# A change to a kernel

A Trainium2 kernel in Tile for eight cores. Each change is traced through the code before it is run; then its result is given, and at the end why.

## The inputs

From the reference program:

~~~python
D_MODEL = 2048
BATCH = 1
SEQ = 256
DEPTH = 1
DN_HEADS = 16
DN_DK = 128
DN_DV = 128
DN_CONV = 4
DN_CHUNK = 64
DN_QK = DN_HEADS * DN_DK
DN_V = DN_HEADS * DN_DV
DA_HEADS = 16
DA_HEAD_DIM = 64
DA_V_DIM = 2 * DA_HEAD_DIM
DA_QK = DA_HEADS * 2 * DA_HEAD_DIM
DA_V = DA_HEADS * DA_V_DIM
Q_BLOCK = 128
D_FF = -(-8 * D_MODEL // (3 * 256)) * 256
DEEPNORM_ALPHA = (2 * DEPTH) ** 0.25
DEEPNORM_BETA = (8 * DEPTH) ** -0.25
LN_EPS = 1e-5
RMS_EPS = 1e-6
IN_SIZES = (DN_QK, DN_QK, DN_V, DN_V, DN_HEADS, DN_HEADS, DA_QK, DA_QK, DA_V, D_MODEL, D_MODEL)
D_IN = sum(IN_SIZES)
kernel_name = 'hybrid_gdn_diffattn_alibi_deepnorm'
_drawn_inputs = setup_float32
def setup_float32(seed: int = 0) -> dict:
    key = jax.random.key(0)
    ks = jax.random.split(key, 16)
    f32 = jnp.float32
    bounds = _partition_bounds()
    def dense(k, shape, fan_in, gain=1.0):
        return jax.random.normal(k, shape, f32) * (gain * fan_in ** -0.5)
    col_scale = np.ones((D_IN,), np.float32)
    col_scale[bounds[2]:bounds[3]] = DEEPNORM_BETA
    col_scale[bounds[8]:bounds[9]] = DEEPNORM_BETA
    x = jax.random.normal(ks[0], (BATCH, SEQ, D_MODEL), f32)
    w_in = dense(ks[1], (DEPTH, D_MODEL, D_IN), D_MODEL) * jnp.asarray(col_scale)
    conv_w = dense(ks[2], (DEPTH, DN_CONV, 2 * DN_QK + DN_V), DN_CONV)
    a_log = jnp.log(jax.random.uniform(ks[3], (DEPTH, DN_HEADS), f32, 1.0, 16.0))
    dt = jnp.exp(jax.random.uniform(ks[4], (DEPTH, DN_HEADS), f32, math.log(1e-3), math.log(1e-1)))
    dt_bias = dt + jnp.log(-jnp.expm1(-dt))
    dn_norm_w = 1.0 + 0.02 * jax.random.normal(ks[5], (DEPTH, DN_DV), f32)
    da_lambda = 0.1 * jax.random.normal(ks[6], (DEPTH, 4, DA_HEAD_DIM), f32)
    da_norm_w = 1.0 + 0.02 * jax.random.normal(ks[7], (DEPTH, DA_V_DIM), f32)
    w_branch_a = dense(ks[8], (DEPTH, DN_V, D_MODEL), DN_V, DEEPNORM_BETA)
    w_branch_b = dense(ks[9], (DEPTH, DA_V, D_MODEL), DA_V, DEEPNORM_BETA)
    w_out = dense(ks[10], (DEPTH, D_MODEL, D_MODEL), D_MODEL, DEEPNORM_BETA)
    ln_g = 1.0 + 0.02 * jax.random.normal(ks[11], (DEPTH, 2, D_MODEL), f32)
    ln_b = 0.02 * jax.random.normal(ks[12], (DEPTH, 2, D_MODEL), f32)
    w_gate = dense(ks[13], (DEPTH, D_MODEL, D_FF), D_MODEL, DEEPNORM_BETA)
    w_up = dense(ks[14], (DEPTH, D_MODEL, D_FF), D_MODEL, DEEPNORM_BETA)
    w_down = dense(ks[15], (DEPTH, D_FF, D_MODEL), D_FF, DEEPNORM_BETA)
    return {'x': x, 'w_in': w_in, 'conv_w': conv_w, 'a_log': a_log, 'dt_bias': dt_bias,
            'dn_norm_w': dn_norm_w, 'da_lambda': da_lambda, 'da_norm_w': da_norm_w,
            'w_branch_a': w_branch_a, 'w_branch_b': w_branch_b, 'w_out': w_out,
            'ln_g': ln_g, 'ln_b': ln_b, 'w_gate': w_gate, 'w_up': w_up, 'w_down': w_down}
def setup_float32(seed=0):
    import zlib
    import numpy as np
    out = dict(_drawn_inputs(seed))
    spreads = {}
    factors = {'a_log': 3.048, 'dn_norm_w': 8.0, 'da_lambda': 3.354, 'da_norm_w': 8.0}
    for name, (base, spread) in spreads.items():
        noise = np.random.default_rng([zlib.crc32(name.encode()), seed]).standard_normal(out[name].shape)
        drawn = base * np.exp(spread * noise) if base else spread * noise
        out[name] = __import__('jax').numpy.asarray(drawn.astype(out[name].dtype))
    for name, factor in factors.items():
        out[name] = (out[name] * factor).astype(out[name].dtype)
    return out
def setup_inputs():
    return {k: jnp.asarray(v).astype(jnp.bfloat16) for k, v in setup_float32(0).items()}
~~~

## The kernel

This version passes the check below. Parts that the changes do not touch are left out, as marked.

~~~python
import ml_dtypes
import numpy as np
import concourse.bass as bass
from concourse import mybir
F32 = mybir.dt.float32
BF = mybir.dt.bfloat16
AF = mybir.ActivationFunctionType
OP = mybir.AluOpType
AX = mybir.AxisListType
ALPHA = 2.0 ** 0.25
RMS_EPS = 1e-6
LN_EPS = 1e-5
SQS = (128 * RMS_EPS * 2.0 ** 13) ** 0.5
SYNC = mybir.DependencyInfo(mybir.DependencyClass.Sync, mybir.DependencyReason.DATA)
ALL = ("core_a", "core_b", "hbm")
DQ, DK, DV, DZ, DB, DA_, AQ, AK, AV, GA, GB = (
    0, 2048, 4096, 6144, 8192, 8208, 8224, 10272, 12320, 14368, 16416)
def input_shard_spec():
    return {
        "a_log": (None, ALL),
        "dt_bias": (None, ALL),
        "w_branch_a": (None, None, ALL),
        "w_branch_b": (None, None, ALL),
        "w_out": (None, None, ALL),
        "w_gate": (None, None, ALL),
        "w_up": (None, None, ALL),
        "w_down": (None, ALL, None),
    }
def _consts():
    i = np.arange(128)
    same = (i[:, None] // 64) == (i[None, :] // 64)
    le = i[:, None] <= i[None, :]
    c = {}
    c["ident"] = np.eye(128)
    c["sup"] = (i[:, None] > i[None, :]) & same
    c["tri"] = le & same
    c["tri64"] = (i[:, None] % 64) <= np.arange(64)[None, :]
    c["id64"] = (i[:, None] % 64) == np.arange(64)[None, :]
    c["big"] = np.where((i[:, None] % 64) > np.arange(64)[None, :], 1e30, 0.0)
    c["ones"] = np.ones((128, 128))
    c["onesi"] = np.full((128, 1), 1.0 / 128)
    c["oneq"] = np.full((128, 1), 2.0 ** -13)
    sel = np.zeros((128, 32))
    sel[i, i % 16] = 0.5
    c["sel"] = sel
    c["ch"] = np.stack([i < 64, i >= 64], 1)
    off, parts, n = {}, [], 0
    for k, v in c.items():
        off[k] = (n, v.shape[1])
        parts.append(v.astype(np.float32))
        n += v.shape[1]
    bfp = np.concatenate(parts, 1).astype(ml_dtypes.bfloat16)
    k = np.arange(256)
    dist = (128 + i)[:, None] - k[None, :]
    base = np.where(dist >= 0, -dist, -1e30).astype(np.float32)
    m4 = ((i[:, None] % 32) == (i[None, :] % 32)).astype(np.float32) * 0.25
    fp = np.concatenate([base, m4], 1).astype(np.float32)
    h = np.arange(1, 17, dtype=np.float64)
    slopes = (2.0 ** (-8.0 * h / 16)).astype(np.float32).reshape(8, 2)
    return off, bfp, fp, slopes
class Plan:
    def __init__(self):
        self.free = {"P": 0.0, "V": 0.0, "S": 0.0, "G": 0.0}
        self.ev, self.chains, self.cur, self.held = {}, [], None, {}
    def add(self, pri, gen, scope=None):
        self.chains.append({"pri": pri, "gen": gen, "t": 0.0, "last": None, "ev": [], "lock": None, "scope": scope})
    def op(self, eng, cost):
        c = self.cur
        if c is None:
            return
        start = max(self.free[eng], c["t"] + (0.2 if c["last"] not in (None, eng) else 0.0))
        self.free[eng] = c["t"] = start + cost
        c["last"] = eng
    def done(self, name, lag=0.0):
        self.ev[name] = (self.cur["t"] if self.cur else 0.0) + lag
    def side(self):
        return _Side(self)
    def release(self, name):
        self.held[name] -= 1
    def ready(self, c):
        if any(e not in self.ev for e in c["ev"]):
            return None
        if c["lock"] and self.held.get(c["lock"][0], 0) >= c["lock"][1]:
            return None
        t = c["t"] + (0.2 if c["last"] not in (None, "P") else 0.0)
        return max([t] + [self.ev[e] for e in c["ev"]])
# ... lines 87 to 127 left out
    def __init__(self, plan):
        self.p = plan
    def __enter__(self):
        self.save = (self.p.cur["t"], self.p.cur["last"])
    def __exit__(self, *a):
        self.p.cur["t"], self.p.cur["last"] = self.save
class Eng:
    def __init__(self, real, key, plan):
        self._a = (real, key, plan)
    def __getattr__(self, name):
        real, key, plan = self._a
# ... lines 139 to 163 left out
def kernel(tc, ins, outs):
    nc = tc.nc
    plan = Plan()
    V, S, G, T = (Eng(e, k, plan) for e, k in ((nc.vector, "V"), (nc.scalar, "S"), (nc.gpsimd, "G"), (nc.tensor, "P")))
# ... lines 168 to 170 left out
    sl_d = nc.inline_tensor(slopes, name="sl_tab")
    pidv = nc.vector.partition_id()
    ET = mybir.EngineType
    with tc.sbuf_pool(name="sb", bufs=1) as sb, tc.psum_pool(name="ps", bufs=1) as pp:
        def t_(name, shape, dt=BF, tag=None, bufs=1):
            if tag is None:
                return sb.tile(shape, dt, name=name)
            return sb.tile(shape, dt, name=name, tag=tag, bufs=bufs)
        def d_(name, shape, dt=BF, tag=None, bufs=1):
            if tag is None:
                return dnp.tile(shape, dt, name=name)
            return dnp.tile(shape, dt, name=name, tag=tag, bufs=bufs)
        late = []
        def l_(name, shape, dt=BF, tag=None, bufs=1):
            if tag is None:
                return late[0].tile(shape, dt, name=name)
            return late[0].tile(shape, dt, name=name, tag=tag, bufs=bufs)
        cnt = [0]
        def ps(tag, shape, dt=F32):
            cnt[0] += 1
            return pp.tile(shape, dt, name=f"{tag}_{cnt[0]}", tag=tag, bufs={"acc": 2, "op": 2, "dn": 4}[tag])
        og = [[t_(f"og{b}{t}", [128, 16, 128]) for t in range(2)] for b in range(2)]
        mg = [t_(f"mg{t}", [128, 16, 128]) for t in range(2)]
        yg = og[0]
        sg = [t_(f"sg{t}", [128, 8, 2], F32) for t in range(2)]
        dg = [a[:].rearrange("p a b -> p (a b)") for a in og[1]]
        fg = [a[:].rearrange("p (j a) b -> p j (a b)", j=4) for a in mg]
        groups = [list(range(8))]
        shared = [a[:] for a in (*og[0], *og[1], *mg, *sg)]
        clock = [1.2]
        loads = []
        def ld(out, in_, us, name=None, eng=None, gap=0):
            d = (eng or nc.sync).dma_start(out=out, in_=in_)
            if gap and len(loads) >= gap:
                tc.add_manual_dep(d.ins, loads[-gap].ins.name, SYNC, reason="pace weight loads")
            loads.append(d)
            clock[0] += us
            if name:
                plan.ev[name] = clock[0] + 2.1
        cb = t_("cb", list(bfp.shape))
        C = {k: cb[:, o:o + n] for k, (o, n) in off.items()}
        dn_scope = tc.sbuf_pool(name="dnp", bufs=1)
        dnp = dn_scope.__enter__()
        xr = dnp.tile([128, 2, 2048], BF, name="xr", tag="x8", bufs=1)
        xv = ins["x"][0].rearrange("(t p) c -> p t c", p=128)
        win = ins["w_in"][0].rearrange("(k p) c -> p k c", p=128)
        wqkv = t_("wqkv", [128, 3, 16, 256], tag="W1")
        wmid = {"k": wqkv[:, 0], "v": wqkv[:, 1], "q": wqkv[:, 2]}
        ald = t_("ald", [128, 4])
        ld(cb[:, 0:128], cb_d[:, 0:128], 0.2, eng=nc.scalar)
        ld(ald[:, 0:2], ins["a_log"][0, :].partition_broadcast(128), 0.05)
        ld(ald[:, 2:4], ins["dt_bias"][0, :].partition_broadcast(128), 0.05)
        for j in range(4):
            ld(xr[:, :, 512 * j:512 * j + 512], xv[:, :, 512 * j:512 * j + 512], 0.8, f"x{j}", nc.sync if j % 2 else nc.scalar)
        pid = nc.sync.partition_id()
        def wcol(o):
            return bass.ds(pid * 256 + o, 256)
        wba = t_("wba", [128, 16, 32])
        cw4 = t_("cw4", [4, 3, 256])
        nhalf = t_("nhalf", [128, 4], F32)
# ... lines 231 to 233 left out
        cf = t_("cf", list(fp.shape), F32)
# ... lines 235 to 238 left out
        wda = t_("wda", [128, 3, 16, 256], tag="W2")
        for i_, nm in enumerate(("aq", "ak", "av")):
            wmid[nm] = wda[:, i_]
        for nm in ("z", "ga", "gb"):
            wmid[nm] = t_("w" + nm, [128, 16, 256])
        for nm, o, q in (("k", DK, 4), ("v", DV, 4), ("aq", AQ, 4), ("ak", AK, 2), ("q", DQ, 4), ("z", DZ, 2), ("av", AV, 2), ("ga", GA, 2), ("gb", GB, 2)):
            for j in range(q):
                ks = slice(16 // q * j, 16 // q * (j + 1))
                ld(wmid[nm][:, ks, :], win[:, ks, wcol(o)], 3.18 / q, f"w{nm}{j}")
            if nm == "k":
                ld(wba[:], win[:, :, DB:DB + 32], 0.9, "wba")
                ld(cb[:, 128:], cb_d[:, 128:], 0.5, "cb")
            if nm == "aq":
                ld(cf[:], cf_d[:, :], 0.6)
                ld(slp[:], sl_d[bass.ds(pid, 1), :].partition_broadcast(128), 0.05, "cf")
                ld(nw[:, 0:1], ins["dn_norm_w"][0, :].unsqueeze(1), 0.05)
                ld(nw[:, 1:2], ins["da_norm_w"][0, :].unsqueeze(1), 0.05)
                ld(lmb[:], ins["da_lambda"][0].rearrange("a d -> d a"), 0.1)
                ld(lnr[0:16, :], ins["ln_g"][0, 0, :].rearrange("(k p) -> k p", p=128), 0.02)
                ld(lnr[16:32, :], ins["ln_b"][0, 0, :].rearrange("(k p) -> k p", p=128), 0.02, "small")
        for nm in ("w_branch_a", "w_branch_b", "w_out"):
            w = wmid[nm] = t_(nm, [128, 16, 256])
            v = ins[nm][0].rearrange("(k p) c -> p k c", p=128)
            for j in range(2):
                ks = slice(8 * j, 8 * j + 8)
                ld(w[:, ks, :], v[:, ks, :], 1.59, f"{nm}{j}", gap=3)
        lg = t_("lg", [128, 512])
        lb = t_("lb", [128, 512])
        with tc.collective(replica_groups=groups, shared_outs=shared, sems=16) as cc, \
                tc.manual_schedule(engines={ET.PE, ET.DVE, ET.Activation, ET.Pool}):
            sem = iter(cc.sems)
            def gather(name, dst, src, pattern, how="repeat", us=3.4):
                s = next(sem)
                inc = cc.remote_dma_broadcast_einops(dst, src, remote_sem=s, **{how: pattern})
                cc.wait_inc(s, inc, acquire=[dst])
                plan.done(name, us)
            xT = t_("xT", [128, 16, 256])
            xown = t_("xown", [128, 2, 256], F32)
            U = [slice(0, 64), slice(64, 128)]
# ... lines 278 to 280 left out
            dg_ = d_("dgc", [128, 6, 4, 128])
            sil = d_("sil", [128, 6, 256])
            QKD = d_("QKD", [128, 4, 128])
            hbs = {nm: d_(f"hb{nm}", [128, 2, 260]) for nm in "qkv"}
            for nm in "kvq":
                G.memset(hbs[nm][:, :, 0:4], 0.0)
            G.memset(QKD[:], 0.0)
            S.activation(ea[:, 0:2], ald[:, 0:2], AF.Exp)
            S.activation(ea[:, 2:4], ea[:, 0:2], AF.Softplus)
            warm = d_("warm", [128, 512])
            V.memset(warm[:], 0.0)
            wps_ = ps("dn", [128, 512])
            for _ in range(7):
                T.matmul(wps_[:], warm[:, 0:128], warm[:], start=True, stop=True)
            def setup():
                for j in range(4):
                    yield f"x{j}"
                    for kk in range(2):
                        p = ps("dn", [128, 2, 2, 128], BF)
                        for a in range(2):
                            k = 4 * j + 2 * kk + a
                            for t in range(2):
                                T.transpose(p[:, a, t, :], xr[:, t, 128 * k:128 * k + 128], C["ident"])
                        k = 4 * j + 2 * kk
                        with plan.side():
                            (V.tensor_copy if kk else S.copy)(xT[:, k:k + 2, :].rearrange("p a (t f) -> p a t f", t=2), p[:])
                            plan.done(f"xT{j}")
                plan.done("xT", 0.7)
            def convw():
                yield ["cw4", "xT0"]
                cwp = ps("dn", [128, 6, 4], BF)
                for s_ in range(3):
                    for h in range(2):
                        T.transpose(cwp[:, 2 * s_ + h, :], cw4[:, s_, 128 * h:128 * h + 128], C["ident"][0:4, 0:4])
                V.tensor_copy(cw[:], cwp[:])
                yield "xT"
                V.tensor_scalar(xown[:], xT[:, bass.ds(pidv * 2, 2), :], ALPHA, None, OP.mult)
                for s_ in (1, 2, 0):
                    for h in range(2):
                        i_ = 2 * s_ + h
                        V.tensor_tensor(dg_[:, i_], C["ident"].unsqueeze(1).to_broadcast([128, 4, 128]), cw[:, i_, :].unsqueeze(2).to_broadcast([128, 4, 128]), OP.mult)
                    plan.done(f"dgc{s_}")
                    if s_ == 1:
# ... lines 324 to 326 left out
                        plan.done("w4", 0.2)
            def block(nm, p, rows, evs, ts_=slice(0, 256)):
                w = wmid[nm]
                n = 0
                per = len(evs)
                for k0 in range(0, 16, 16 // per):
                    yield evs[k0 * per // 16]
                    for k in range(k0, k0 + 16 // per):
                        for h in range(2):
                            T.matmul(p[:, h, :], w[:, k, 128 * h:128 * h + 128], rows[:, k, ts_], start=(k == 0 and h == 0), stop=(k == 15), skip_group_check=True)
                            n += 1
                            if n % (4 if p.shape[2] == 128 else 2) == 0 and n < 32:
                                yield None
# ... lines 340 to 353 left out
                cp_ = ps("dn", [128, 2, 256])
# ... lines 355 to 368 left out
            EGB = d_("EGB", [128, 2, 4, 64])
            def decay():
                yield ["w4", "xT"]
                bap = ps("dn", [128, 2, 4])
# ... lines 373 to 394 left out
                dtp = ps("dn", [128, 4, 64])
# ... lines 396 to 398 left out
                    T.matmul(dtp[U[u]], C["ident"][U[u], U[u]], C["big"][U[u]].unsqueeze(1).to_broadcast([64, 4, 64]), start=False, stop=True, skip_group_check=True, tile_position=(64 * u, 64 * u))
# ... lines 400 to 403 left out
                gsp = ps("dn", [128, 16])
# ... lines 405 to 410 left out
            def decayq():
                yield ["silq", "egs"]
                gbp = [ps("dn", [128, 4, 64]) for u in range(2)]
                for u in range(2):
                    for i_ in range(2):
                        T.matmul(gbp[u][:], C["ones"][U[u], :], Rhl[U[u], i_], start=i_ == 0, stop=i_ == 1, tile_position=(64 * u, 0))
                for u in range(2):
                    S.activation(EGB[:, u], gbp[u][:], AF.Exp, scale=-1.0)
                plan.done("EGB")
            def kslice(h, n):
                return sil[:, 2 + h, 64 * n:64 * n + 64]
            def tile8(fn):
                for b in range(4):
                    for u in range(2):
                        fn(b, U[u], u)
            def prod(l_, r_):
                p = ps("dn", [128, 4, 64])
                tile8(lambda b, q, u: T.matmul(p[q, b, :], l_[q, b, :], r_[q, b, :], start=b == 0, stop=True, skip_group_check=True, tile_position=(64 * u, 64 * u)))
                return p
            ks_ = d_("ks_", [128, 3, 4], F32)
# ... lines 431 to 433 left out
            kt = d_("kt", [128, 4, 128])
            vt = d_("vt", [128, 4, 128])
            wT = d_("wT", [128, 2, 4, 64])
            xvn = d_("xvn", [128, 4, 128], F32)
            vn = d_("vn", [128, 4, 128])
            bias = d_("bias", [128, 2, 256], F32)
            Sst = [None] + [d_(f"S{n}", [128, 2, 128]) for n in (1, 2, 3)]
            def delta():
                yield ["silk", "DTs"]
                sqk = d_("sqk", [128, 2, 256])
                S.activation(sqk[:], sil[:, 2:4, :], AF.Square)
                yield None
                ksp = ps("dn", [128, 4])
                for t in range(2):
                    for h in range(2):
                        T.matmul(ksp[:, 2 * t + h:2 * t + h + 1], sqk[:, h, 128 * t:128 * t + 128], C["ones"][:, 0:1], start=(t + h == 0), stop=True, skip_group_check=True)
                kkp = ps("dn", [128, 4, 64])
                for t in range(2):
                    for h in range(2):
                        for u in range(2):
                            kk = kslice(h, 2 * t + u)
                            T.matmul(kkp[U[u], 2 * t + h, :], kk, kk, start=(t + h == 0), stop=True, skip_group_check=True, tile_position=(0, 64 * u))
                V.tensor_scalar(ks_[:, 0, :], ksp[:], 4 * RMS_EPS, None, OP.add)
                V.reciprocal(kab[:], ks_[:, 0, :])
                V.tensor_tensor(kab[:], kab[:], nbeta[:].rearrange("p t h -> p (t h)"), OP.mult)
                DTb = d_("DTb", [128, 4, 64])
                V.tensor_tensor(DTb[:], DTs[:], kab[:].unsqueeze(2).to_broadcast([128, 4, 64]), OP.mult)
                NT = d_("NT0", [128, 4, 64], tag="NT", bufs=2)
                V.tensor_tensor(NT[:], kkp[:], DTb[:], OP.mult)
                with plan.side():
                    V.tensor_scalar(hbr[:], kab[:], -0.5, None, OP.mult)
                    G.tensor_tensor(out=ks_[:, 1, :], in0=ks_[:, 0, :], in1=nhalf[:], op=OP.pow)
                    G.tensor_tensor(ks_[:, 2, :], ks_[:, 0, :], ks_[:, 1, :], OP.mult)
                    plan.done("rk")
                yield None
                npp = ps("dn", [128, 4, 64], BF)
                tile8(lambda b, q, u: T.transpose(npp[q, b, :], NT[q, b, :], C["ident"][q, q], tile_position=(64 * u, 64 * u)))
                N = d_("N0", [128, 4, 64], tag="N", bufs=3)
                S.copy(N[:], npp[:])
                XT = d_("XT0", [128, 4, 64], tag="XT", bufs=2)
# ... lines 474 to 476 left out
                for lv in range(1, 7):
# ... lines 478 to 483 left out
                    if lv < 6:
                        N = d_(f"N{lv}", [128, 4, 64], tag="N", bufs=3)
                        with plan.side():
                            S.copy(N[:], n2[:])
                        if lv < 5:
                            NT = d_(f"NT{lv}", [128, 4, 64], tag="NT", bufs=2)
                            V.tensor_copy(NT[:], n2t[:])
                    if lv > 1:
# ... lines 492 to 497 left out
                        XT = XTn
                    yield None
                yield ["kg", "vt"]
                up = ps("dn", [128, 4, 128])
# ... lines 502 to 504 left out
                    wp = ps("dn", [128, 4, 64])
# ... lines 506 to 519 left out
                        wsp = ps("dn", [128, 2, 128])
# ... lines 521 to 528 left out
                        sp_ = ps("dn", [128, 2, 128])
# ... lines 530 to 540 left out
                kp = ps("dn", [128, 4, 128], BF)
# ... lines 542 to 553 left out
            def vtok():
                yield ["silv", "rk"]
                vp = ps("dn", [128, 4, 128], BF)
                for t in range(2):
                    for h in range(2):
                        T.transpose(vp[:, 2 * t + h, :], sil[:, 4 + h, 128 * t:128 * t + 128], C["ident"])
                for b in range(4):
                    S.activation(vt[:, b, :], vp[:, b, :], AF.Copy, scale=ks_[:, 2, b:b + 1])
                plan.done("vt")
# ... lines 563 to 568 left out
                qkp = ps("dn", [128, 4, 64])
# ... lines 570 to 609 left out
            def gate(nm, t):
                yield [f"w{nm}0", "xT"]
                yield ("acc", 2)
                ts_ = slice(128 * t, 128 * t + 128)
                p = ps("acc", [128, 2, 128])
                yield from block(nm, p, xT, [f"w{nm}0", f"w{nm}1"], ts_)
                o = gates[nm]
                if nm == "z":
                    tt = d_(f"tz{t}", [128, 2, 128])
                    S.activation(tt[:], p[:], AF.Tanh, scale=0.5)
                    V.scalar_tensor_tensor(o[:, :, ts_], tt[:], 1.0, p[:], OP.add, OP.mult)
                else:
                    S.activation(o[:, :, ts_], p[:], AF.Tanh, scale=0.5)
                plan.release("acc")
                plan.done(f"{nm}{t}_")
# ... lines 625 to 638 left out
                lnp = ps("dn", [128, 32], BF)
# ... lines 640 to 642 left out
                lmp = ps("dn", [128, 2])
# ... lines 644 to 653 left out
                mp = ps("dn", [128, 2])
# ... lines 655 to 664 left out
                    V.tensor_scalar(dd[:, h, :], C["ident"], rc[:, 1, h:h + 1], None, OP.mult)
                yield None
                rp = ps("dn", [128, 2, 128])
# ... lines 668 to 677 left out
            def dn_out(t):
                yield [f"vn{2 * t + 1}", f"S{2 * t + 1}", "qd", f"z{t}_", "small_"]
                yield ("op", 2)
                op_ = ps("op", [128, 2, 128])
                for h in range(2):
                    T.matmul(op_[:, h, :], vn[:, 2 * t + h, :], QKD[:, 2 * t + h, :], start=(h == 0), stop=False, skip_group_check=True)
                    for n in (2 * t, 2 * t + 1):
                        if n == 0:
                            continue
                        o = 64 * (n % 2)
                        T.matmul(op_[:, h, o:o + 64], Sst[n][:, h, :], qd[:, h, 64 * n:64 * n + 64], start=False, stop=True, skip_group_check=True)
                yield from rms(op_, 0, t)
            def diff(t):
# ... lines 691 to 694 left out
                    def x8v(*shape):
                        n = int(np.prod(shape))
                        v = x8[:, pos[0]:pos[0] + n]
                        pos[0] += n
                        return v.rearrange("p (a b c) -> p a b c" if len(shape) == 3 else "p (a b) -> p a b", **dict(zip("abc", shape)))
# ... lines 700 to 703 left out
                W = 128 * (t + 1)
# ... lines 705 to 707 left out
                    sc = ps("dn", [128, 2, W])
# ... lines 709 to 728 left out
                ptp = ps("dn", [128, 2, t + 1, 128], BF)
# ... lines 730 to 742 left out
            def load_ab():
                yield "mainq"
                wA = sb.tile([128, 2, 16, 384], BF, name="wA", tag="W1", bufs=1)
                gv, uv = (ins[nm][0].rearrange("(k p) c -> p k c", p=128) for nm in ("w_gate", "w_up"))
                qs_ = [slice(4 * q, 4 * q + 4) for q in range(4)]
                for ks in qs_:
                    ld(wA[:, 0, ks, :], gv[:, ks, 0:384], 1.2, gap=3)
                    ld(wA[:, 1, ks, :], uv[:, ks, 0:384], 1.2, gap=3)
                yield "av"
                wB = sb.tile([128, 16, 640], BF, name="wB", tag="W2", bufs=1)
                for ks in qs_:
                    ld(wB[:, ks, 0:320], gv[:, ks, 384:704], 1.0, gap=2)
                    ld(wB[:, ks, 384:640], uv[:, ks, 384:640], 0.8, gap=2)
                for ks in (slice(0, 8), slice(8, 16)):
                    ld(wB[:, ks, 320:384], uv[:, ks, 640:704], 0.73, gap=2)
                wAB.extend((wA, wB))
                plan.done("wAB")
            def open_late():
                dn_scope.__exit__(None, None, None)
                scope = tc.sbuf_pool(name="late", bufs=1, reuse_waits="tile")
                late.append(scope.__enter__())
                late.append(scope)
                wd = l_("wd", [128, 6, 2048])
                late.append(wd)
                V.memset(wd[64:128, 5, :], 0.0)
                for t in range(2):
                    hT = l_(f"hT{t}", [128, 6, 128])
                    V.memset(hT[64:128, 5, :], 0.0)
                    hTs.append(hT)
                    xs = l_(f"xs{t}", [128, 16, 32])
                    V.memset(xs[:, :, 16:32], 0.0)
                    xss.append(xs)
                    xns.append(l_(f"xn{t}", [128, 16, 128]))
                plan.ev["late"] = max(plan.free.values())
            def load_wd():
                yield ["late", "sent_y0"]
                wd = late[2]
                first = len(loads)
                for j in range(6):
                    n = 128 if j < 5 else 64
                    for o in (0, 1024):
                        ld(wd[0:n, j, o:o + 1024], ins["w_down"][0][128 * j:128 * j + n, o:o + 1024], 0.8, gap=2)
                for d in loads[first:first + 2]:
                    tc.add_manual_dep(d.ins, trig["y0"].ins.name, SYNC, reason="exchange first")
                for j in range(4):
                    ld(lg[32 * j:32 * j + 32, :], ins["ln_g"][0, 1, 512 * j:512 * j + 512].partition_broadcast(32), 0.1, gap=2)
                    ld(lb[32 * j:32 * j + 32, :], ins["ln_b"][0, 1, 512 * j:512 * j + 512].partition_broadcast(32), 0.1, gap=2)
                plan.done("wd", 14.0)
            trig = {}
            hTs, xss, xns = [], [], []
            def merge(t):
                ts_ = slice(128 * t, 128 * t + 128)
                mm = [None, None]
                order = ((1, "w_branch_b", tgb, "gb"), (0, "w_branch_a", tga, "ga"))
                for br, nm, tg, gn in order:
                    yield [f"og{br}{t}", f"{gn}{t}_"]
                    yield ("acc", 2)
                    p = ps("acc", [128, 2, 128])
                    yield from block(nm, p, og[br][t], [f"{nm}0", f"{nm}1"], slice(0, 128))
                    m_ = t_(f"m{br}{t}", [128, 2, 128], F32, tag="mm", bufs=4)
                    V.scalar_tensor_tensor(m_[:], tg[:, :, ts_], 1.0, p[:], OP.add, OP.mult)
                    plan.release("acc")
                    mm[br] = m_
                mb = t_(f"mb{t}", [128, 2, 128], tag="mb", bufs=2)
                V.tensor_tensor(mb[:], mm[0][:], mm[1][:], OP.add)
                gather(f"mg{t}", mg[t][:], mb[:], "R p h f -> S p (R h) f")
                yield f"mg{t}"
                yield ("acc", 2)
                p = ps("acc", [128, 2, 128])
                yield from block("w_out", p, mg[t], ["w_out0", "w_out1"], slice(0, 128))
                yb = t_(f"yb{t}", [128, 2, 128], tag="yb", bufs=2)
                V.scalar_tensor_tensor(yb[:], p[:], 0.5, xown[:, :, ts_], OP.mult, OP.add)
                plan.release("acc")
                s1 = next(sem)
                inc = cc.remote_dma_broadcast_einops(yg[t][:], yb[:], remote_sem=s1, repeat="R p h f -> S p (R h) f")
                plan.done(f"yy{t}", 3.4)
                trig[f"y{t}"] = cc.last_trigger
                plan.done(f"sent_y{t}")
                ysq = t_(f"ysq{t}", [128, 2, 128], tag="ysq", bufs=1)
                S.activation(ysq[:], yb[:], AF.Square)
                yield None
                stp = ps("dn", [128, 2])
                for i_, src in enumerate((yb, ysq)):
                    for c in range(2):
                        T.matmul(stp[:, i_:i_ + 1], src[:, c, :], C["ones"][:, 0:1], start=(i_ == 0 and c == 0), stop=c == 1, skip_group_check=True)
                st = t_(f"st{t}", [128, 2], F32)
                V.tensor_scalar(st[:], stp[:], 1.0 / 2048, None, OP.mult)
                inc += cc.remote_dma_broadcast_einops(sg[t][:], st[:], remote_sem=s1, repeat="R p s -> S p R s")
                cc.wait_inc(s1, inc, acquire=[yg[t][:], sg[t][:]])
                plan.done(f"y{t}", 2.2)
            def ln1(t):
                yield [f"y{t}", f"yy{t}", "late"]
                mv = l_(f"mv{t}", [128, 4], F32)
                V.tensor_reduce(mv[:, 0:2], sg[t][:].rearrange("p r s -> p s r"), AX.X, OP.add)
                dd = l_(f"dd{t}", [128, 2, 128])
                V.scalar_tensor_tensor(mv[:, 2:3], mv[:, 0:1], mv[:, 0:1], mv[:, 1:2], OP.mult, OP.subtract)
                V.tensor_scalar(mv[:, 2:3], mv[:, 2:3], -1.0, LN_EPS, OP.mult, OP.add)
                V.tensor_scalar(dd[:, 0, :], C["ident"], mv[:, 0:1], None, OP.mult)
                G.tensor_tensor(out=mv[:, 3:4], in0=mv[:, 2:3], in1=nhalf[:, 0:1], op=OP.pow)
                yield None
                V.tensor_scalar(dd[:, 1, :], C["ident"], mv[:, 3:4], None, OP.mult)
                yield None
                bp = ps("dn", [128, 2, 128])
                T.matmul(bp[:], C["ones"], dd[:], start=True, stop=True)
                bc = l_(f"bc{t}", [128, 2, 128])
                S.copy(bc[:], bp[:])
                xn = xns[t]
                for q in range(4):
                    if q:
                        yield None
                    qs = slice(4 * q, 4 * q + 4)
                    yv = yg[t][:, qs, :]
                    V.tensor_tensor(yv, yv, bc[:, 0:1, :].to_broadcast([128, 4, 128]), OP.subtract)
                    V.tensor_tensor(yv, yv, bc[:, 1:2, :].to_broadcast([128, 4, 128]), OP.mult)
                    for k in range(4 * q, 4 * q + 4):
                        with plan.side():
                            if k % 4 == 1:
                                V.tensor_scalar(xn[:, k, :], yg[t][:, k, :], lnc[:, k:k + 1], lnc[:, 16 + k:17 + k], OP.mult, OP.add)
                            elif k % 4 == 2:
                                G.tensor_scalar(xn[:, k, :], yg[t][:, k, :], lnc[:, k:k + 1], lnc[:, 16 + k:17 + k], OP.mult, OP.add)
                            else:
                                S.activation(xn[:, k, :], yg[t][:, k, :], AF.Identity, bias=lnc[:, 16 + k:17 + k], scale=lnc[:, k:k + 1])
                    plan.done(f"xn{t}{q}", 0.8)
                plan.cur["t"] += 1.0
                yield None
                V.tensor_scalar(xss[t][:, :, 0:16], xn[:, :, bass.ds(pidv * 16, 16)], ALPHA, None, OP.mult)
            def ffn(t):
                yield [f"xn{t}0", "wAB"]
                wA, wB = wAB
                xn = xns[t]
                hT = hTs[t]
                for cp in range(3):
                    tag = ("op", "acc")[cp % 2]
                    yield (tag, 2)
                    p = ps(tag, [128, 2, 2, 128])
                    order = [(ci, i_, k) for ci in range(2) for i_ in range(1 if cp == 2 and ci else 2) for k in range(16)]
                    if cp == 0:
                        order.sort(key=lambda e: e[2])
                    for n, (ci, i_, k) in enumerate(order):
                        if cp == 0 and n % 16 == 0:
                            yield f"xn{t}{n // 16}"
                        c = 2 * cp + ci
                        if c < 3:
                            lw = wA[:, i_, k, 128 * c:128 * c + 128]
                        elif c < 5:
                            lw = wB[:, k, 384 * i_ + 128 * c - 384:384 * i_ + 128 * c - 256]
                        else:
                            lw = wB[:, k, 256:384]
                        T.matmul(p[:, ci, i_, :], lw, xn[:, k, :], start=n == 0, stop=k == 15, skip_group_check=True)
                        if n % 4 == 3 and n + 1 < len(order):
                            yield None
                    tt = l_(f"ft{t}{cp}", [128, 2, 128], tag="ft", bufs=2)
                    gg = l_(f"fgg{t}{cp}", [128, 2, 128], F32, tag="fgg", bufs=2)
                    S.activation(tt[:], p[:, :, 0, :], AF.Tanh, scale=0.5)
                    V.scalar_tensor_tensor(gg[:], tt[:], 1.0, p[:, :, 0, :], OP.add, OP.mult)
                    if cp < 2:
                        V.tensor_tensor(hT[:, 2 * cp:2 * cp + 2, :], gg[:], p[:, :, 1, :], OP.mult)
                    else:
                        V.tensor_tensor(hT[:, 4, :], gg[:, 0, :], p[:, 0, 1, :], OP.mult)
                        V.tensor_tensor(hT[0:64, 5, :], gg[0:64, 1, :], p[64:128, 1, 0, :], OP.mult)
                    plan.release(tag)
                    if cp < 2:
                        plan.cur["t"] = plan.free["P"]
                plan.done(f"h{t}")
            def down(t):
                yield [f"h{t}", "wd"]
                ds_ = l_(f"ds{t}", [128, 2048])
                wd = late[2]
                for j in range(4):
                    p = ps("dn", [128, 512])
                    for c in range(6):
                        T.matmul(p[:], hTs[t][:, c, :], wd[:, c, 512 * j:512 * j + 512], start=c == 0, stop=c == 5)
                        if c % 2 == 1 and c < 5:
                            plan.cur["t"] = plan.free["P"]
                    o = 512 * j
                    with plan.side():
                        S.copy(ds_[:, o:o + 256], p[:, 0:256])
                    with plan.side():
                        V.tensor_copy(ds_[:, o + 256:o + 512], p[:, 256:512])
                        if j % 2:
                            hs = slice(1024 * (j // 2), 1024 * (j // 2) + 1024)
                            gather(f"dg{t}{j // 2}", dg[t][:, hs], ds_[:, hs], "R (S p) f -> S (R p) f", "rearrange", 2.8)
                    yield None
            def final(t):
                yield f"h{t}" if t else "dg00"
                yield ("op", 2)
                fp_ = ps("op", [128, 512])
                xs = xss[t]
                for j in range(4):
                    for i_ in range(4):
                        T.matmul(fp_[32 * j:32 * j + 32, 128 * i_:128 * i_ + 128], xs[:, 4 * j + i_, :], C["ident"], start=i_ == 0, stop=False, skip_group_check=True, tile_position=(0, 32 * j))
                for hf in range(2):
                    yield f"dg{t}{hf}"
                    for j in (2 * hf, 2 * hf + 1):
                        T.matmul(fp_[32 * j:32 * j + 32, :], C["sel"], dg[t][:, 512 * j:512 * j + 512], start=False, stop=True, skip_group_check=True, tile_position=(0, 32 * j))
                b6 = l_(f"b6{t}", [128, 6], F32)
                V.bn_stats(b6[:], fp_[:])
                mv = l_(f"fmv{t}", [128, 2], F32)
                V.bn_aggr(mv[:], b6[:])
                V.scalar_tensor_tensor(mv[:, 1:2], mv[:, 0:1], mv[:, 0:1], mv[:, 1:2], OP.mult, OP.add)
                yield None
                tp = ps("dn", [128, 2])
                T.matmul(tp[:], cf[:, 256:384], mv[:], start=True, stop=True)
                ms = l_(f"fms{t}", [128, 4], F32)
                V.tensor_copy(ms[:, 0:2], tp[:])
                V.scalar_tensor_tensor(ms[:, 2:3], ms[:, 0:1], ms[:, 0:1], ms[:, 1:2], OP.mult, OP.subtract)
                V.tensor_scalar(ms[:, 2:3], ms[:, 2:3], -1.0, LN_EPS, OP.mult, OP.add)
                G.tensor_tensor(out=ms[:, 3:4], in0=ms[:, 2:3], in1=nhalf[:, 0:1], op=OP.pow)
                f0 = l_(f"f0{t}", [128, 512], F32, tag="f0")
                V.scalar_tensor_tensor(f0[:], fp_[:], ms[:, 0:1], lg[:], OP.subtract, OP.mult)
                plan.release("op")
                f1 = l_(f"f1{t}", [128, 512])
                V.scalar_tensor_tensor(f1[:], f0[:], ms[:, 3:4], lb[:], OP.mult, OP.add)
                yield None
                for hf in range(2):
                    s1 = next(sem)
                    inc = 0
                    js = slice(2 * hf, 2 * hf + 2)
                    for j in (2 * hf, 2 * hf + 1):
                        inc += cc.remote_dma_broadcast_einops(fg[t][:, j, :], f1[32 * j:32 * j + 16, :], remote_sem=s1, repeat="R t f -> S (R t) f")
                    cc.wait_inc(s1, inc, acquire=[fg[t][:, js, :]])
                    nc.sync.dma_start(out=outs[0][0][128 * t:128 * t + 128, 1024 * hf:1024 * hf + 1024], in_=fg[t][:, js, :].rearrange("p j f -> p (j f)"))
            def start(f, *a):
                def g():
                    yield None
                    yield from f(*a)
                return g()
            for pri, gen, scope in (
                (0, setup(), "dn"), (1, convw(), "dn"), (2, decay(), "dn"), (2, delta(), "dn"),
                (10, start(conv, 1, "k", 1.5), "dn"), (11, start(conv, 2, "v", 4), "dn"), (14, start(conv, 0, "q", 4), "dn"),
                (4.4, decayq(), "dn"), (3, ktok(), "dn"), (3.5, vtok(), "dn"), (4.5, qside(), "dn"), (6, small(), "dn"),
                (12, proj("aq"), "dn"), (13, proj("ak"), "dn"), (16, proj("av"), "dn"), (15, gate("z", 0), "dn"),
                (3, dn_out(0), "dn"), (5, diff(0), "dn"), (6, diff(1), "dn"), (4, dn_out(1), "dn"),
                (17, gate("ga", 0), "late0"), (18, gate("gb", 0), "late0"), (19, gate("z", 1), "dn"),
                (21, gate("ga", 1), "late0"), (20, gate("gb", 1), "late0"),
                (-1, load_ab(), None), (-1, load_wd(), None), (6.5, merge(0), None), (6.6, merge(1), None),
                (2, ln1(0), None), (3, ln1(1), None), (7, ffn(0), None), (9, ffn(1), None), (8, down(0), None), (10, down(1), None),
                (1, final(0), None), (1, final(1), None),
            ):
                plan.add(pri, gen, scope)
            plan.run([("dn", open_late)])
            late[1].__exit__(None, None, None)
~~~

## The check

Each version is built for the chip and then run in the instruction-level simulator with its race detector on. The run must end, and the outputs must be finite and agree with the reference within bounds. A version can fail by a data race, a semaphore race, a deadlock, NaN or inf, wrong values, a read of memory that it has not written, or a refusal by the build. The simulator fills memory that was never written with NaN and refuses most reads of bytes that still belong to an earlier tile. Tile gives a tile its slot at its first write; tiles of one tag take their slots in the order in which the code first writes them, while other ready work may be reordered; a deadlock over slots is found when the kernel is built.

## Change 1, to the kernel above

~~~diff
--- before.py
+++ after.py
@@ -24,7 +24,7 @@
         "w_out": (None, None, ALL),
         "w_gate": (None, None, ALL),
         "w_up": (None, None, ALL),
-        "w_down": (None, ALL, None),
+        "w_down": (None, None, ALL),
     }
 def _consts():
     i = np.arange(128)
@@ -189,14 +189,15 @@
         def ps(tag, shape, dt=F32):
             cnt[0] += 1
             return pp.tile(shape, dt, name=f"{tag}_{cnt[0]}", tag=tag, bufs={"acc": 2, "op": 2, "dn": 4}[tag])
-        og = [[t_(f"og{b}{t}", [128, 16, 128]) for t in range(2)] for b in range(2)]
+        fy = [t_(f"fy{t}", [128, 8 * 268]) for t in range(2)]
+        og = [[a[:, 0:2048].rearrange("p (a b) -> p a b", a=16) for a in fy], [t_(f"og1{t}", [128, 16, 128]) for t in range(2)]]
         mg = [t_(f"mg{t}", [128, 16, 128]) for t in range(2)]
+        hx = [t_(f"hx{t}", [128, 16, 128]) for t in range(2)]
         yg = og[0]
         sg = [t_(f"sg{t}", [128, 8, 2], F32) for t in range(2)]
-        dg = [a[:].rearrange("p a b -> p (a b)") for a in og[1]]
-        fg = [a[:].rearrange("p (j a) b -> p j (a b)", j=4) for a in mg]
+        hg = [[a[t][:].rearrange("p (r c) b -> p r c b", c=2) for a in (og[1], mg, hx)] for t in range(2)]
         groups = [list(range(8))]
-        shared = [a[:] for a in (*og[0], *og[1], *mg, *sg)]
+        shared = [a[:] for a in (*fy, *og[1], *mg, *hx, *sg)]
         clock = [1.2]
         loads = []
         def ld(out, in_, us, name=None, eng=None, gap=0):
@@ -262,8 +263,6 @@
             for j in range(2):
                 ks = slice(8 * j, 8 * j + 8)
                 ld(w[:, ks, :], v[:, ks, :], 1.59, f"{nm}{j}", gap=3)
-        lg = t_("lg", [128, 512])
-        lb = t_("lb", [128, 512])
         with tc.collective(replica_groups=groups, shared_outs=shared, sems=16) as cc, \
                 tc.manual_schedule(engines={ET.PE, ET.DVE, ET.Activation, ET.Pool}):
             sem = iter(cc.sems)
@@ -287,7 +286,7 @@
             G.memset(QKD[:], 0.0)
             S.activation(ea[:, 0:2], ald[:, 0:2], AF.Exp)
             S.activation(ea[:, 2:4], ea[:, 0:2], AF.Softplus)
-            warm = d_("warm", [128, 512])
+            warm = d_("warm", [128, 512], tag="th", bufs=2)
             V.memset(warm[:], 0.0)
             wps_ = ps("dn", [128, 512])
             for _ in range(7):
@@ -440,7 +439,7 @@
             Sst = [None] + [d_(f"S{n}", [128, 2, 128]) for n in (1, 2, 3)]
             def delta():
                 yield ["silk", "DTs"]
-                sqk = d_("sqk", [128, 2, 256])
+                sqk = d_("sqk", [128, 2, 256], tag="orr", bufs=2)
                 S.activation(sqk[:], sil[:, 2:4, :], AF.Square)
                 yield None
                 ksp = ps("dn", [128, 4])
@@ -762,32 +761,32 @@
                 scope = tc.sbuf_pool(name="late", bufs=1, reuse_waits="tile")
                 late.append(scope.__enter__())
                 late.append(scope)
-                wd = l_("wd", [128, 6, 2048])
+                wd = l_("wd", [128, 6, 8, 256])
                 late.append(wd)
-                V.memset(wd[64:128, 5, :], 0.0)
+                late.append(l_("lg", [128, 2048]))
+                late.append(l_("lb", [128, 2048]))
                 for t in range(2):
                     hT = l_(f"hT{t}", [128, 6, 128])
                     V.memset(hT[64:128, 5, :], 0.0)
                     hTs.append(hT)
-                    xs = l_(f"xs{t}", [128, 16, 32])
-                    V.memset(xs[:, :, 16:32], 0.0)
-                    xss.append(xs)
+                    xss.append(l_(f"xs{t}", [128, 2, 128]))
                     xns.append(l_(f"xn{t}", [128, 16, 128]))
                 plan.ev["late"] = max(plan.free.values())
             def load_wd():
                 yield ["late", "sent_y0"]
                 wd = late[2]
                 first = len(loads)
+                wv = ins["w_down"][0].rearrange("(r f) n -> r f n", r=8)
                 for j in range(6):
                     n = 128 if j < 5 else 64
-                    for o in (0, 1024):
-                        ld(wd[0:n, j, o:o + 1024], ins["w_down"][0][128 * j:128 * j + n, o:o + 1024], 0.8, gap=2)
+                    for r in (0, 4):
+                        ld(wd[0:n, j, r:r + 4, :], wv[r:r + 4, 128 * j:128 * j + n, :].rearrange("r p n -> p r n"), 0.8, gap=2)
                 for d in loads[first:first + 2]:
                     tc.add_manual_dep(d.ins, trig["y0"].ins.name, SYNC, reason="exchange first")
-                for j in range(4):
-                    ld(lg[32 * j:32 * j + 32, :], ins["ln_g"][0, 1, 512 * j:512 * j + 512].partition_broadcast(32), 0.1, gap=2)
-                    ld(lb[32 * j:32 * j + 32, :], ins["ln_b"][0, 1, 512 * j:512 * j + 512].partition_broadcast(32), 0.1, gap=2)
-                plan.done("wd", 14.0)
+                for o in (0, 1024):
+                    ld(late[3][:, o:o + 1024], ins["ln_g"][0, 1, o:o + 1024].partition_broadcast(128), 0.8, gap=2)
+                    ld(late[4][:, o:o + 1024], ins["ln_b"][0, 1, o:o + 1024].partition_broadcast(128), 0.8, gap=2)
+                plan.done("wd", 12.0)
             trig = {}
             hTs, xss, xns = [], [], []
             def merge(t):
@@ -865,7 +864,8 @@
                     plan.done(f"xn{t}{q}", 0.8)
                 plan.cur["t"] += 1.0
                 yield None
-                V.tensor_scalar(xss[t][:, :, 0:16], xn[:, :, bass.ds(pidv * 16, 16)], ALPHA, None, OP.mult)
+                V.tensor_scalar(xss[t][:], xn[:, bass.ds(pidv * 2, 2), :], 2.0 * ALPHA, None, OP.mult)
+                plan.done(f"xs{t}")
             def ffn(t):
                 yield [f"xn{t}0", "wAB"]
                 wA, wB = wAB
@@ -901,67 +901,52 @@
                         V.tensor_tensor(hT[:, 4, :], gg[:, 0, :], p[:, 0, 1, :], OP.mult)
                         V.tensor_tensor(hT[0:64, 5, :], gg[0:64, 1, :], p[64:128, 1, 0, :], OP.mult)
                     plan.release(tag)
+                    gather(f"h{t}{cp}", hg[t][cp], hT[:, 2 * cp:2 * cp + 2, :], "R p c f -> S p R c f")
                     if cp < 2:
                         plan.cur["t"] = plan.free["P"]
-                plan.done(f"h{t}")
             def down(t):
-                yield [f"h{t}", "wd"]
-                ds_ = l_(f"ds{t}", [128, 2048])
+                yield [f"xs{t}", "wd"]
+                yield ("op", 2)
                 wd = late[2]
-                for j in range(4):
-                    p = ps("dn", [128, 512])
-                    for c in range(6):
-                        T.matmul(p[:], hTs[t][:, c, :], wd[:, c, 512 * j:512 * j + 512], start=c == 0, stop=c == 5)
-                        if c % 2 == 1 and c < 5:
-                            plan.cur["t"] = plan.free["P"]
-                    o = 512 * j
+                p = ps("op", [128, 256])
+                for i_ in range(2):
+                    T.matmul(p[:, 128 * i_:128 * i_ + 128], xss[t][:, i_, :], C["ident"], start=i_ == 0, stop=False, skip_group_check=True)
+                for cp in range(3):
+                    yield f"h{t}{cp}"
+                    for r in range(8):
+                        for ci in range(2):
+                            n = 64 if cp == 2 and ci else 128
+                            T.matmul(p[:], hg[t][cp][0:n, r, ci, :], wd[0:n, 2 * cp + ci, r, :], start=False, stop=cp == 2, skip_group_check=True)
+                        if r % 2 and r < 7:
+                            yield None
+                yb = l_(f"fyb{t}", [128, 134], F32)
+                with plan.side():
+                    V.bn_stats(yb[:, 128:134], p[:])
+                S.copy(yb[:, 0:128].bitcast(BF), p[:])
+                plan.release("op")
+                fv = fy[t][:].bitcast(F32).rearrange("p (r f) -> p r f", r=8)
+                gather(f"f{t}", fv, yb[:], "R p f -> S p R f")
+            def final(t):
+                yield f"f{t}"
+                fv = fy[t][:].rearrange("p (r f) -> p r f", r=8)
+                mv = l_(f"fmv{t}", [128, 4], F32)
+                V.bn_aggr(mv[:, 0:2], fv[:, :, 256:268].bitcast(F32))
+                V.tensor_scalar(mv[:, 1:2], mv[:, 1:2], 4 * LN_EPS, None, OP.add)
+                G.tensor_tensor(out=mv[:, 2:3], in0=mv[:, 1:2], in1=nhalf[:, 0:1], op=OP.pow)
+                V.scalar_tensor_tensor(mv[:, 3:4], mv[:, 0:1], -1.0, mv[:, 2:3], OP.mult, OP.mult)
+                u = l_(f"fu{t}", [128, 4, 512], tag="fu", bufs=1)
+                for q in range(4):
+                    uq = u[:, q, :]
+                    u2 = uq.rearrange("p (a b) -> p a b", a=2)
                     with plan.side():
-                        S.copy(ds_[:, o:o + 256], p[:, 0:256])
-                    with plan.side():
-                        V.tensor_copy(ds_[:, o + 256:o + 512], p[:, 256:512])
-                        if j % 2:
-                            hs = slice(1024 * (j // 2), 1024 * (j // 2) + 1024)
-                            gather(f"dg{t}{j // 2}", dg[t][:, hs], ds_[:, hs], "R (S p) f -> S (R p) f", "rearrange", 2.8)
-                    yield None
-            def final(t):
-                yield f"h{t}" if t else "dg00"
-                yield ("op", 2)
-                fp_ = ps("op", [128, 512])
-                xs = xss[t]
-                for j in range(4):
-                    for i_ in range(4):
-                        T.matmul(fp_[32 * j:32 * j + 32, 128 * i_:128 * i_ + 128], xs[:, 4 * j + i_, :], C["ident"], start=i_ == 0, stop=False, skip_group_check=True, tile_position=(0, 32 * j))
-                for hf in range(2):
-                    yield f"dg{t}{hf}"
-                    for j in (2 * hf, 2 * hf + 1):
-                        T.matmul(fp_[32 * j:32 * j + 32, :], C["sel"], dg[t][:, 512 * j:512 * j + 512], start=False, stop=True, skip_group_check=True, tile_position=(0, 32 * j))
-                b6 = l_(f"b6{t}", [128, 6], F32)
-                V.bn_stats(b6[:], fp_[:])
-                mv = l_(f"fmv{t}", [128, 2], F32)
-                V.bn_aggr(mv[:], b6[:])
-                V.scalar_tensor_tensor(mv[:, 1:2], mv[:, 0:1], mv[:, 0:1], mv[:, 1:2], OP.mult, OP.add)
-                yield None
-                tp = ps("dn", [128, 2])
-                T.matmul(tp[:], cf[:, 256:384], mv[:], start=True, stop=True)
-                ms = l_(f"fms{t}", [128, 4], F32)
-                V.tensor_copy(ms[:, 0:2], tp[:])
-                V.scalar_tensor_tensor(ms[:, 2:3], ms[:, 0:1], ms[:, 0:1], ms[:, 1:2], OP.mult, OP.subtract)
-                V.tensor_scalar(ms[:, 2:3], ms[:, 2:3], -1.0, LN_EPS, OP.mult, OP.add)
-                G.tensor_tensor(out=ms[:, 3:4], in0=ms[:, 2:3], in1=nhalf[:, 0:1], op=OP.pow)
-                f0 = l_(f"f0{t}", [128, 512], F32, tag="f0")
-                V.scalar_tensor_tensor(f0[:], fp_[:], ms[:, 0:1], lg[:], OP.subtract, OP.mult)
-                plan.release("op")
-                f1 = l_(f"f1{t}", [128, 512])
-                V.scalar_tensor_tensor(f1[:], f0[:], ms[:, 3:4], lb[:], OP.mult, OP.add)
-                yield None
-                for hf in range(2):
-                    s1 = next(sem)
-                    inc = 0
-                    js = slice(2 * hf, 2 * hf + 2)
-                    for j in (2 * hf, 2 * hf + 1):
-                        inc += cc.remote_dma_broadcast_einops(fg[t][:, j, :], f1[32 * j:32 * j + 16, :], remote_sem=s1, repeat="R t f -> S (R t) f")
-                    cc.wait_inc(s1, inc, acquire=[fg[t][:, js, :]])
-                    nc.sync.dma_start(out=outs[0][0][128 * t:128 * t + 128, 1024 * hf:1024 * hf + 1024], in_=fg[t][:, js, :].rearrange("p j f -> p (j f)"))
+                        yq = fv[:, 2 * q:2 * q + 2, 0:256]
+                        if q % 2:
+                            S.activation(u2, yq, AF.Identity, bias=mv[:, 3:4], scale=mv[:, 2:3])
+                        else:
+                            V.tensor_scalar(u2, yq, mv[:, 0:1], mv[:, 2:3], OP.subtract, OP.mult)
+                        V.tensor_tensor(uq, uq, late[3][:, 512 * q:512 * q + 512], OP.mult)
+                        V.tensor_tensor(uq, uq, late[4][:, 512 * q:512 * q + 512], OP.add)
+                        nc.sync.dma_start(out=outs[0][0][128 * t:128 * t + 128, 512 * q:512 * q + 512], in_=uq)
             def start(f, *a):
                 def g():
                     yield None
@@ -976,7 +961,7 @@
                 (17, gate("ga", 0), "late0"), (18, gate("gb", 0), "late0"), (19, gate("z", 1), "dn"),
                 (21, gate("ga", 1), "late0"), (20, gate("gb", 1), "late0"),
                 (-1, load_ab(), None), (-1, load_wd(), None), (6.5, merge(0), None), (6.6, merge(1), None),
-                (2, ln1(0), None), (3, ln1(1), None), (7, ffn(0), None), (9, ffn(1), None), (8, down(0), None), (10, down(1), None),
+                (2, ln1(0), None), (3, ln1(1), None), (7, ffn(0), None), (8, ffn(1), None), (9, down(0), None), (10, down(1), None),
                 (1, final(0), None), (1, final(1), None),
             ):
                 plan.add(pri, gen, scope)
~~~

### Trace

1. Hunks in order.
 - `w_down` is now sharded on its last axis: 5632 x 256 per core.
 - `fy{t}` [128, 2144] replaces `og0{t}`, with `og[0]` a view of columns 0:2048. `hx{t}` is new, and `hg[t]` views `og[1][t]`, `mg[t]`, `hx[t]`. `dg` and `fg` go.
 - `lg`, `lb` move to the late pool as [128, 2048].
 - `warm` joins tag `th`, `sqk` joins tag `orr`.
 - `open_late`: `wd` becomes [128, 6, 8, 256] without its memset, and `xs{t}` becomes [128, 2, 128].
 - `load_wd` loads by source rank r. `ln1` writes `xss` whole and signals `xs{t}`.
 - `ffn` gathers three pieces per t. `down` accumulates in one `op` tile and gathers `f{t}`. `final` uses only V, S and G, then stores.
 - Priorities: ffn(1) 8, down(0) 9.

2. Semaphores, `sems=16`. New uses: six `h{t}{cp}` and two `f{t}`, which is 8. Removed were four `dg` and four in `final`, so eight leave and eight come. The total equals that of the passing version. Each gather has its own semaphore and one wait, so no two waits share increments.

3. Shapes of the FFN exchange. D_FF = 5632, and 5632/8 = 704 = 5·128 + 64. For r = 0, j = 0 the load takes `wv[0:4, 0:128, :]` as p r n into `wd[0:128, 0, 0:4, :]`, [128, 4, 256] on both sides. For j = 5, n = 64 and the rows are 640:704. The gather puts rank R's chunk pair at `hg[t][cp][:, R, :, :]`. Thus `hg[t][cp][0:n, r, ci, :]` and `wd[0:n, 2 * cp + ci, r, :]` name the same hidden rows, 704r + 128(2cp+ci) onward. The pairing is right at r = 0, 4 and 7.

4. Is anything unwritten read? `wd[64:128, 5]` lost its memset, but `n = 64 if cp == 2 and ci` keeps the matmul off it. The third gather sends `hT[:, 4:6, :]`, whose rows 64:128 of chunk 5 still come from `V.memset(hT[64:128, 5, :], 0.0)`. `xss` is wholly written before `xs{t}`, and `lg`/`lb` get both 1024-column halves. `yb` gets floats 0:128 from `S.copy` (256 bf16) and 128:134 from `bn_stats`. Every byte has a writer.

5. PSUM accumulation in `down`. `p` [128, 256] fp32 is 1 KiB in its own bank. i_=0 starts and clears the bank's bits; i_=1 finds clear bits in columns 128:256 and overwrites; the 48 later matmuls add over all 256 columns. That is what the Trainium skill's PSUM page gives for a first matmul with `first_mm` followed by others without it. `bn_stats` on V and `copy` on S read the same bank, a collision if simultaneous; Tile orders same-bank accesses of two engines within a tensor.

6. Arithmetic. `gg` is 2·silu(gate), so the FFN sum is doubled, and `xss` carries 2·ALPHA. `p` is twice the residual, its variance four times, and the added constant `4 * LN_EPS` matches. On S, `mv[:, 3:4]` = -mean·rstd is the bias; on V, subtract then mult gives the same. The result is rounded to bf16 at `uq` three times, which is small. `sel`'s 0.5 is not needed, since normalisation removes the factor.

7. The statistics view. A row of 268 bf16 is 536 bytes, a multiple of 4, and columns 256:268 begin 512 bytes in. The bitcast gives [128, 8, 6] at step 134 floats, element-aligned. All eight records cover 256 elements, so `bn_aggr` yields mean and variance of 2048.

8. Can a peer's h piece land in `og[1][t]` or `mg[t]` while this core reads it? The sender's `ffn(t)` follows its wait on `y{t}` from all eight cores. This core sends y only after `yb`, which needs the `w_out` matmuls (reading `mg[t]`), after `mb`, after the branch-b matmuls (reading `og[1][t]`). Those reads have completed. `hx{t}` has no other use.

9. Can a peer's `f{t}` land in `fy[t]` while `ln1` still uses `yg[t]`? The sender's last `down` matmuls wait for `h{t}2` from every core. This core sends that after its ffn matmuls over all 16 `xn` chunks, each written by the V, S or G instruction that read `yg`. Columns 2048:2144 have no earlier user. The order is transitive and closed.

10. Deadlock over `op`? `down` takes its slot at `xs{t}` and `wd`, before the h pieces exist. If both downs held a slot before ffn(0)'s cp=2 took one, nothing could move. ffn(0) has priority 7 against 9 and 10, and `plan.cur["t"] = plan.free["P"]` keeps its time near the PE's between passes. down(1) also needs `xs1`, at the end of the second exchange, and `wd`, put 12 µs after its loads are planned. If down(0) and ffn(1) hold the two slots, ffn(1) releases without needing ffn(0). The picking code in `run` is left out, so this stays a small risk. Once ffn(0) is through, down(0) always finishes.

11. `fu`, bufs=1: `final(1)`'s first write must follow the four stores of `final(0)`. All of `final(0)` is emitted after its one yield, and the stores depend on nothing in `final(1)`; the cost is a wait, no cycle. `fyb`, `fmv` are separate per t.

12. Space, main pool, bytes: fy 8576; og1, mg, hx 24576; W1, W2, three mid weights, three late weights 98304; xT and xown 10240; cb 1480; wba, cw4, cf 4096; merge tiles 6656; sg 128. That is 154056, plus gate outputs of 2048 or 3072 and small tiles whose lines are left out. Late: wd 24576, lg/lb 8192, xn 8192, hT 3072, xs 1024, dd/bc 2048, ft/fgg 3072, fu 4096, fyb 1072, about 55.4 KB. Together near 211.5–212.5 thousand against about 208 KiB. The dn side grows by 6528 − 2048 = 4480. The sums are tight and cannot be completed.

13. `warm` and `sqk` under shared tags: both are last read by early matmuls (seven warm-ups; `ksp`), so they release before later users. The other tiles of `th` and `orr` are in left-out lines.

14. Weighing. No certain fault is met. Possible ones are SBUF space at build, then the `op` lock order. The riskiest new access is the remote `f{t}` into `fy[t]`, closed by `yield f"h{t}{cp}"` with the gathers that wait for all cores. The forecast is a pass.

Verdict before the run: it passes the check (chance of passing: 70 in 100).

### Result

The version passed the check.

## Why change 1 passed

A near version produced NaN or inf:

~~~text
concourse.bass_interp.WorkerFailure: Worker process crashed during simulation: 1 (exit code 1), 2 (exit code 1), 4 (exit code 1), 5 (exit code 1), 7 (exit code 1)
Worker 1 raised bass_rust.NonfiniteError: fyb0_2112 has 1 nan elements, 0.002915111940298507%
(The other workers' errors are in this exception's `raised`, and on stderr.)
~~~

From that version to this one:

~~~diff
--- before.py
+++ after.py
@@ -920,10 +920,10 @@
                         if r % 2 and r < 7:
                             yield None
-                yb = l_(f"fyb{t}", [128, 268])
+                yb = l_(f"fyb{t}", [128, 134], F32)
                 with plan.side():
-                    V.bn_stats(yb[:, 256:268].bitcast(F32), p[:])
-                S.copy(yb[:, 0:256], p[:])
+                    V.bn_stats(yb[:, 128:134], p[:])
+                S.copy(yb[:, 0:128].bitcast(BF), p[:])
                 plan.release("op")
-                fv = fy[t][:].rearrange("p (r f) -> p r f", r=8)
+                fv = fy[t][:].bitcast(F32).rearrange("p (r f) -> p r f", r=8)
                 gather(f"f{t}", fv, yb[:], "R p f -> S p R f")
             def final(t):
~~~

The place most likely to break is the packet `yb`, which carries two number formats in one row: 256 bf16 values and six fp32 statistics. In the near version the tile was `[128, 268]` in bf16, and `V.bn_stats` wrote fp32 through a bitcast into columns 256:268. Read as bf16, the low half of an fp32 number is an arbitrary 16-bit pattern and can have an all-ones exponent. The message fits exactly: `fyb0_2112 has 1 nan elements, 0.002915111940298507%` is 1 of 128·268 = 34304 bf16 elements. The message does not name the column, but the passing run does: the bytes are the same there, so a NaN among the 256 values would have stopped that run, at the latest where `final` reads them as bf16, and an all-ones exponent in an upper half would have made the fp32 statistic itself NaN or inf. The element is the low half of a finite statistic.

Now `yb = l_(f"fyb{t}", [128, 134], F32)` lets each statistic be judged as the finite fp32 it is. The bf16 pairs are safe in that type too: the upper bf16 supplies the fp32 exponent, so a finite upper half makes a finite word. `fy[t][:].bitcast(F32)` types the receiving side alike, and `final` still reads columns 0:256 as bf16 and 256:268 as fp32.

The percentage in the message shows that the whole of `yb` was judged as bf16, the type in which the near version's gather reads `yb[:]`. A tile's declaration alone does not decide it: `fy{t}` is declared bf16 in the version that passed, and `final` reads the same statistics from it through an fp32 view. The copied bytes are the same in both versions, so the near failure is the checker's; on a chip, not run.

The trace in hindsight. The forecast was right. Steps 3 to 9 decided it: pairing, written bytes, accumulation, scaling, the statistics view and the two remote overwrites. Step 4 ("Every byte has a writer") and step 7 cover the bytes of `yb` and the alignment of the received rows, but never ask how the bits read in the type that the gather uses, which is what separates this version from the near one. The pass settles the doubts left open in steps 10 and 12: the `op` order does not deadlock in the built schedule, and the pools fit. Step 10 rested on the left-out `run`, and steps 12 and 13 on left-out tiles.

To carry over. When a change packs fp32 and bf16 values into one tile for a transfer, check that every element is finite in the type in which the transfer reads it. Finite bf16 pairs read as fp32 are finite, but fp32 halves read as bf16 need not be.
